# A change to a kernel

A Trainium2 kernel in Tile. Each change is traced through the code before it is run; then its result is given, and at the end why.

## The inputs

From the reference program:

~~~python
D_MODEL = 1024
BATCH = 1
SEQ = 1024
DEPTH = 1
DEC_BATCH = 1
DEC_SEQ = 64
PAST_LEN = 128
CHUNK = 64
EPS = 1e-6
ROPE_THETA = 10000.0
N_HEADS_A = 8
N_KV_A = 2
GROUP_A = N_HEADS_A // N_KV_A
HD_A = 64
D_ATT_A = N_HEADS_A * HD_A
D_KV_A = N_KV_A * HD_A
N_IDX_HEADS = 8
D_IDX = 32
D_QIDX = N_IDX_HEADS * D_IDX
IDX_SCALE = (N_IDX_HEADS * D_IDX) ** -0.5
TOPK_MAX = 256
Q_BLOCK = 128
POOL_WINDOWS = (2, 4, 8, 16)
N_POOL_GROUPS = 4
POOL_GROUP = 128
D_POOL = N_POOL_GROUPS * POOL_GROUP
POOL_HIST = 15
N_MEM = 256
N_HEADS_M = 4
HD_M = 128
D_MEM_ATT = N_HEADS_M * HD_M
N_BRANCH = 3
D_FF = -(-(8 * D_MODEL) // (3 * 256)) * 256
IN_WIDTHS = (D_ATT_A, D_KV_A, D_KV_A, D_QIDX, D_IDX, N_IDX_HEADS, D_POOL, D_MEM_ATT, N_BRANCH * D_MODEL)
D_IN = D_ATT_A + 2 * D_KV_A + D_QIDX + D_IDX + N_IDX_HEADS + D_POOL + D_MEM_ATT + N_BRANCH * D_MODEL
kernel_name = 'hybrid_dsa_pool_memory_streaming_step'
_drawn_inputs = setup_inputs
def setup_inputs(seed: int = 0) -> dict:
    key = jax.random.key(seed)
    ks = jax.random.split(key, 32)
    f32 = jnp.float32
    L = DEPTH
    def nrm(k, shape, scale):
        return jax.random.normal(k, shape, f32) * scale
    def gain(k, shape):
        return 1.0 + 0.1 * jax.random.normal(k, shape, f32)
    return {
        'x_prompt': nrm(ks[0], (BATCH, SEQ, D_MODEL), 1.0),
        'x_sample': nrm(ks[1], (DEC_BATCH, DEC_SEQ, D_MODEL), 1.0),
        'mem_prompt': nrm(ks[2], (BATCH, N_MEM, D_MODEL), 1.0),
        'cache_a_k': nrm(ks[3], (L, DEC_BATCH, PAST_LEN, N_KV_A, HD_A), 1.0),
        'cache_a_v': nrm(ks[4], (L, DEC_BATCH, PAST_LEN, N_KV_A, HD_A), 1.0),
        'cache_idx_k': nrm(ks[5], (L, DEC_BATCH, PAST_LEN, D_IDX), 1.0),
        'cache_pool': nrm(ks[6], (L, DEC_BATCH, POOL_HIST, D_POOL), 1.0),
        'cache_mem_k': nrm(ks[7], (L, DEC_BATCH, N_MEM, N_HEADS_M, HD_M), 1.0),
        'cache_mem_v': nrm(ks[8], (L, DEC_BATCH, N_MEM, N_HEADS_M, HD_M), 1.0),
        'g_mix': gain(ks[9], (L, D_MODEL)),
        'w_in': nrm(ks[10], (L, D_MODEL, D_IN), D_MODEL ** -0.5),
        'g_qa': gain(ks[11], (L, HD_A)),
        'g_ka': gain(ks[12], (L, HD_A)),
        'g_kidx': gain(ks[13], (L, D_IDX)),
        'g_qm': gain(ks[14], (L, HD_M)),
        'g_mem': gain(ks[15], (L, D_MODEL)),
        'w_mem_kv': nrm(ks[16], (L, D_MODEL, 2 * D_MEM_ATT), D_MODEL ** -0.5),
        'g_km': gain(ks[17], (L, HD_M)),
        'w_pool': nrm(ks[18], (L, N_POOL_GROUPS, POOL_GROUP, POOL_GROUP), POOL_GROUP ** -0.5),
        's_pool': gain(ks[19], (L, D_POOL)),
        'w_oa': nrm(ks[20], (L, D_ATT_A, D_MODEL), D_ATT_A ** -0.5),
        'w_ob': nrm(ks[21], (L, D_POOL, D_MODEL), D_POOL ** -0.5),
        'w_om': nrm(ks[22], (L, D_MEM_ATT, D_MODEL), D_MEM_ATT ** -0.5),
        'w_out': nrm(ks[23], (L, D_MODEL, D_MODEL), D_MODEL ** -0.5),
        'g_ffn': gain(ks[24], (L, D_MODEL)),
        'w_gate': nrm(ks[25], (L, D_MODEL, D_FF), D_MODEL ** -0.5),
        'w_up': nrm(ks[26], (L, D_MODEL, D_FF), D_MODEL ** -0.5),
        'w_down': nrm(ks[27], (L, D_FF, D_MODEL), D_FF ** -0.5),
    }
def setup_inputs(seed=0):
    import zlib
    import numpy as np
    out = dict(_drawn_inputs(seed))
    spreads = {}
    factors = {'g_qa': 4.926, 'g_qm': 8.0}
    for name, (base, spread) in spreads.items():
        noise = np.random.default_rng([zlib.crc32(name.encode()), seed]).standard_normal(out[name].shape)
        drawn = base * np.exp(spread * noise) if base else spread * noise
        out[name] = jnp.asarray(drawn.astype(out[name].dtype))
    for name, factor in factors.items():
        out[name] = (out[name] * factor).astype(out[name].dtype)
    return out
~~~

## The kernel

This version passes the check below. Parts that the changes do not touch are left out, as marked.

~~~python
from contextlib import ExitStack
import concourse.bass as bass
import concourse.tile as tile
from concourse import mybir
from concourse._compat import with_exitstack
from concourse.masks import make_identity
F32 = mybir.dt.float32
F32R = mybir.dt.float32r
AF = mybir.ActivationFunctionType
OP = mybir.AluOpType
AX = mybir.AxisListType
PSUM = bass.MemoryType.PSUM
DRAM = bass.MemoryType.DRAM
D = 1024
KT = D // 128
SEQ = 1024
DEC = 64
PAST = 128
T = SEQ + DEC
NB = 9
TS = [(b * 128, min(128, T - b * 128)) for b in range(NB)]
CH = [(0, 364), (364, 362), (726, 362)]
OCH = [(0, 384), (384, 384), (768, 320)]
SETS = [(0, 512), (512, 576)]
ACH = [(0, 256), (256, 256), (512, 288), (800, 288)]
EPS = 1e-6
HA, HDA = 8, 64
HI, DI = 8, 32
IDX_SCALE = (HI * DI) ** -0.5
NF = 2816 // 128
NP = NF // 2
NEG = -1e30
FPT, FSG = 3, 2
ACT_SEL = (3, 5, 7)
DVE_SEL = (8, 2, 4, 6)
INADM = -3.0e38
F16 = mybir.dt.float16
I32 = mybir.dt.int32
WINDOWS = (2, 4, 8, 16)
@with_exitstack
def encoder_step(ctx: ExitStack, tc: tile.TileContext, a: dict, o: list):
    nc = tc.nc
    V, A, G, PE, SP = nc.vector, nc.scalar, nc.gpsimd, nc.tensor, nc.sync
    const = ctx.enter_context(tc.tile_pool(name="const", bufs=1))
    wp = ctx.enter_context(tc.tile_pool(name="wp", bufs=1))
    wl = ctx.enter_context(tc.tile_pool(name="wl", bufs=1))
    dram = ctx.enter_context(tc.tile_pool(name="dram", bufs=1, space=DRAM))
    ps1_c = tc.tile_pool(name="ps1", bufs=1, space=PSUM)
# ... lines 49 to 51 left out
    ident = const.tile([128, 128], F32, name="ident")
    make_identity(nc, ident)
    ident_r = const.tile([128, 128], F32R, name="ident_r")
    V.tensor_copy(ident_r, ident)
    mone = const.tile([128, 1], F32, name="mone")
    V.memset(mone, -1.0)
    mhalf = const.tile([128, 8], F32, name="mhalf")
    V.memset(mhalf, -0.5)
    def bcast_row(dst, src, off, n):
        SP.dma_start(dst, bass.AP(tensor=src.tensor, offset=src.offset + off, ap=[[0, 128], [1, n]]))
    def col(name, src, n):
        t = const.tile([128, n], F32, name=name)
        SP.dma_start(t, src.rearrange("(c p) -> p c", p=128))
        return t
    def mm(dt=F32):
        return psum[0].tile([128, 512], dt, name="mm", tag="mm", bufs=n_mm[0])
    n_tr = [2]
    def tr(dt=F32):
        return psum[0].tile([128, 1024], dt, name="tr", tag="tr", bufs=n_tr[0])
    def lo_of(lo, src, hi):
        V.tensor_tensor(lo, src, hi.bitcast(F32), op=OP.subtract)
    turn = [0]
    third = [0]
    def round_hi(hi, src):
        turn[0] += 1
        if third[0] and (turn[0] % 2 or third[0] > 1):
            A.copy(hi, src)
        else:
            G.tensor_scalar(hi, src, 1.0, 1.0, op0=OP.mult, op1=OP.mult)
    def split_tiles():
        return [wl.tile([128, 1024], F32R, name=nm, tag=nm, bufs=2) for nm in ("whi", "wlo")]
    def wblock(src, shape, raw=None, hl_=None):
        n = 1
        for s in shape:
            n *= s
        letters = "abc"[:len(shape)]
        pat = f"p ({' '.join(letters)}) -> p {' '.join(letters)}"
        kw = {l: s for l, s in zip(letters, shape)}
        raw = (raw_tile() if raw is None else raw)[:, :n]
        hi, lo = [t[:, :n] for t in (hl_ or split_tiles())]
        SP.dma_start(raw.rearrange(pat, **kw), src)
        round_hi(hi, raw)
        lo_of(lo, raw, hi)
        return hi.rearrange(pat, **kw), lo.rearrange(pat, **kw)
    def matmul3(ps, pairs):
        n = len(pairs) * 3
        i = 0
        for lh, ll, rh, rl in pairs:
            for l, r in ((lh, rh), (lh, rl), (ll, rh)):
                PE.matmul(ps, l, r, start=i == 0, stop=i == n - 1)
                i += 1
    def rstd(r, ss, inv):
        G.tensor_scalar(r, ss, inv, EPS, op0=OP.mult, op1=OP.add)
        G.tensor_tensor(r, r, mhalf[:r.shape[0], :r.shape[1]], op=OP.pow)
    def transpose_split(src, n, hi, lo):
        for g in range(0, KT, 4):
            ps = mm()
            for k in range(4):
                PE.transpose(ps[:, k * 128:k * 128 + n], src[:n, (g + k) * 128:(g + k + 1) * 128], ident[:n, :n])
            pv = ps.rearrange("p (k t) -> p k t", t=128)[:, :, :n]
            A.copy(hi[:, g:g + 4], pv)
            lo_of(lo[:, g:g + 4], pv, hi[:, g:g + 4])
    def row_norm(pool, xt, n, g):
        h = pool.tile([128, D], F32, name="h", tag="h", bufs=2)
        ss = pool.tile([128, 1], F32, name="ss", tag="ss", bufs=3)
        A.activation(h[:n], xt[:n], AF.Square, accum_out=ss[:n])
        r = pool.tile([128, 1], F32, name="rs", tag="rs", bufs=3)
        rstd(r[:n], ss[:n], 1.0 / D)
        V.scalar_tensor_tensor(h[:n], xt[:n], r[:n], g[:n], op0=OP.mult, op1=OP.mult)
        return h
    def rope(pool, out, src, n, heads, hd, C, S):
        half = hd // 2
        sz = heads * hd
        t1 = pool.tile([128, 288], F32, name="rope1", tag="rope1", bufs=1)[:n, :sz].rearrange("p (h d) -> p h d", h=heads)
        t2 = pool.tile([128, 288], F32, name="rope2", tag="rope2", bufs=1)[:n, :sz].rearrange("p (h d) -> p h d", h=heads)
        V.tensor_tensor(t1, src, C[:n, None, :].to_broadcast([n, heads, hd]), op=OP.mult)
        V.tensor_tensor(t2[:, :, :half], src[:, :, half:], S[:n, None, :half].to_broadcast([n, heads, half]), op=OP.mult)
        V.tensor_tensor(t2[:, :, half:], src[:, :, :half], S[:n, None, half:].to_broadcast([n, heads, half]), op=OP.mult)
        V.tensor_tensor(out, t1, t2, op=OP.add)
    def token_major(w, b, n_out):
        t0, n = TS[b]
        ps = mm()[:n, :n_out]
        matmul3(ps, [(hh[:, k, t0:t0 + n], hl[:, k, t0:t0 + n], w[0][:, k], w[1][:, k]) for k in range(KT)])
        return ps
    def tm_weights(pool, src, n, bufs=1):
        hi = pool.tile([128, KT, n], F32R, name="tmhi", tag="tmhi", bufs=bufs)
        lo = pool.tile([128, KT, n], F32R, name="tmlo", tag="tmlo", bufs=bufs)
        step = 1024 // n
        for k0 in range(0, KT, step):
            k1 = min(KT, k0 + step)
            raw = wp.tile([128, 1024], F32, name="raw", tag="raw", bufs=3)[:, :(k1 - k0) * n]
            raw = raw.rearrange("p (k j) -> p k j", j=n)
            SP.dma_start(raw, src[:, k0:k1])
            round_hi(hi[:, k0:k1], raw)
            lo_of(lo[:, k0:k1], raw, hi[:, k0:k1])
        return hi, lo
    def chunks_of(n):
        return [(0, n)] if n <= 512 else [(0, n // 2), (n // 2, n // 2)]
    def bank_view(ps, n):
        c = chunks_of(n)
        return ps.rearrange("p (c x) -> p c x", x=512)[:, :len(c), :c[0][1]]
    def as_view(t, n):
        return t.rearrange("p (c x) -> p c x", x=chunks_of(n)[0][1])
    side_m = dram.tile([KT, 2, 128, T], F32, name="side_m")
    side_a = dram.tile([KT, 2, 128, T], F32, name="side_a")
    gate_b = dram.tile([KT, 128, T], F32, name="gate_b")
    q_a = dram.tile([T, 512], F32, name="q_a")
    q_m = dram.tile([T, 512], F32, name="q_m")
    k_t = dram.tile([128, 2, 2, SEQ + PAST + DEC], F32, name="k_t")
    v_a = dram.tile([T, 128], F32, name="v_a")
    mem_k = dram.tile([256, 512], F32, name="mem_k")
    mem_v = dram.tile([256, 512], F32, name="mem_v")
    def xrows(b):
        return a["x_prompt"][b * 128:(b + 1) * 128] if b < 8 else a["x_sample"]
    def raw_tile():
        return wp.tile([128, 1024], F32, name="raw", tag="raw", bufs=3)
    def head_norm(pool, ps, n, heads, hd, out):
        junk = pool.tile([128, 128], F32, name="hjunk", tag="hjunk", bufs=1)
        ss = pool.tile([128, heads], F32, name="hss", tag="hss", bufs=2)
        for h in range(heads):
            A.activation(junk[:n, :hd], ps[:, h * hd:(h + 1) * hd], AF.Square, accum_out=ss[:n, h:h + 1])
        r = pool.tile([128, heads], F32, name="hr", tag="hr", bufs=2)
        rstd(r[:n], ss[:n], 1.0 / hd)
        pv = ps.rearrange("p (h d) -> p h d", h=heads)
        V.tensor_tensor(out, pv, r[:n, :, None].to_broadcast([n, heads, hd]), op=OP.mult)
    def gate_block(w, xh_, xl_, ps):
        matmul3(ps, [(w[0][:, k], w[1][:, k], xh_[:, k], xl_[:, k]) for k in range(KT)])
    sel_c = tc.tile_pool(name="sel", bufs=1, side="right")
    sel = sel_c.__enter__()
    nkey = [128 * (b + 1) for b in range(8)] + [PAST + DEC]
    score = [sel.tile([128, nkey[b]], F32, name=f"score{b}") for b in range(NB)]
    hpool_c = tc.tile_pool(name="hpool", bufs=1, side="right")
    fil = hpool = hpool_c.__enter__()
    hh = hpool.tile([128, KT, T], F32R, name="hh")
    hl = hpool.tile([128, KT, T], F32R, name="hl")
    def fraw():
        return fil.tile([128, 1024], F32, name="fraw", tag="fraw", bufs=1)
    def fgate(f):
        return wblock(a["w_gates"][f], (KT, 128), fraw())
    def fps(cn):
        return psum[0].tile([128, 512], F32, name="fl", tag="fl", bufs=n_fl[0])[:, :cn]
    def fsig(w, c0, cn):
        ps = fps(cn)
        gate_block(w, hh[:, :, c0:c0 + cn], hl[:, :, c0:c0 + cn], ps)
        sg = fil.tile([128, 384], F32, name="fsg", tag="fsg", bufs=FSG)[:, :cn]
        A.activation(sg, ps, AF.Tanh, scale=0.5)
        return sg
    first = []
    ip_c = tc.tile_pool(name="idx", bufs=1)
    ip = ip_c.__enter__()
    with tc.tile_pool(name="xphase", bufs=1) as xp:
        gmix = xp.tile([128, D], F32, name="gmix")
        for b in range(NB):
            t0, n = TS[b]
            xt = xp.tile([128, D], F32, name="xt", tag="xt", bufs=2) if b % 2 else raw_tile()
# ... lines 207 to 209 left out
            junk = xp.tile([128, D], F16, name="xjunk", tag="xjunk", bufs=1)
            ss = xp.tile([128, 1], F32, name="ss", tag="ss", bufs=3)
            A.activation(junk[:n], xt[:n], AF.Square, accum_out=ss[:n])
            r = xp.tile([128, 1], F32, name="rs", tag="rs", bufs=3)
            rstd(r[:n], ss[:n], 1.0 / D)
            V.scalar_tensor_tensor(xt[:n], xt[:n], r[:n], gmix[:n], op0=OP.mult, op1=OP.mult)
            transpose_split(xt, n, hh[:, :, t0:t0 + n], hl[:, :, t0:t0 + n])
            if b in (0, 2):
                first.append(fgate(8 + len(first)))
    gqm_c = col("gqm_c", a["g_qm"], 1)
    gffn_c = col("gffn_c", a["g_ffn"], 8)
    spool_c = col("spool_c", a["s_pool"], 4)
    V.tensor_scalar(spool_c, spool_c, 0.5, None, op0=OP.mult)
    if True:
        cosi = ip.tile([128, NB, DI], F32, name="cosi")
        sini = ip.tile([128, NB, DI], F32, name="sini")
        SP.dma_start(cosi, a["cos_i"].rearrange("(b p) d -> p b d", p=128))
        SP.dma_start(sini, a["sin_i"].rearrange("(b p) d -> p b d", p=128))
        gk = ip.tile([128, DI], F32, name="gk")
        bcast_row(gk, a["g_kidx"], 0, DI)
        w = tm_weights(ip, a["w_idx"], 296)
        kstack = ip.tile([128, SEQ + PAST + DEC], F32R, name="kstack")
        def stack_key(src, n, c0):
            k4 = ip.tile([128, 4, DI], F32R, name="k4", tag="k4", bufs=2)
            A.copy(k4[:n, 0:2], src[:, None, :].to_broadcast([n, 2, DI]))
            V.tensor_tensor(k4[:n, 2:4], src[:, None, :].to_broadcast([n, 2, DI]),
                            k4[:n, 0:2].bitcast(F32), op=OP.subtract)
            ps = mm(F32R)
            PE.transpose(ps[:, :n], k4[:n].rearrange("p s d -> p (s d)"), ident_r[:n, :n])
            A.copy(kstack[:, c0:c0 + n], ps[:, :n])
        ck = ip.tile([128, DI], F32, name="ck")
        SP.dma_start(ck, a["cache_idx_k"])
        stack_key(ck, 128, SEQ)
        def idx_proj(b):
            t0, n = TS[b]
            ps = token_major(w, b, 296)
            junk = ip.tile([128, DI], F32, name="junk", tag="junk", bufs=1)
            ss = ip.tile([128, 1], F32, name="ss", tag="ss", bufs=2)
            A.activation(junk[:n], ps[:, 256:288], AF.Square, accum_out=ss[:n])
            r = ip.tile([128, 1], F32, name="r", tag="r", bufs=2)
            rstd(r[:n], ss[:n], 1.0 / DI)
            qk = ip.tile([128, 9, DI], F32, name="qk", tag="qk", bufs=2)
            A.copy(qk[:n, :8].rearrange("p h d -> p (h d)"), ps[:, :256])
            V.scalar_tensor_tensor(qk[:n, 8], ps[:, 256:288], r[:n], gk[:n], op0=OP.mult, op1=OP.mult)
            wv = ip.tile([128, HI], F32, name="wv", tag="wv", bufs=4)
            A.mul(wv[:n], ps[:, 288:296], IDX_SCALE)
            qr = ip.tile([128, 9, DI], F32, name="qr", tag="qr", bufs=3)
# ... lines 257 to 259 left out
        def idx_trans(b, qr, wv):
# ... lines 261 to 264 left out
            q4 = ip.tile([128, HI, 4, DI], F32R, name="q4", tag="q4", bufs=1)
# ... lines 266 to 269 left out
            qt = ip.tile([128, HI, 128], F32R, name="qt", tag="qt", bufs=2)
# ... lines 271 to 276 left out
        def idx_scores(b, qt, wv):
# ... lines 278 to 280 left out
            for h in range(HI):
                rl = ip.tile([128, 1024], F32, name="rl", tag="rl", bufs=2)
# ... lines 283 to 300 left out
    with tc.tile_pool(name="mem", bufs=1) as mp:
        gmem = mp.tile([128, D], F32, name="gmem")
        bcast_row(gmem, a["g_mem"], 0, D)
        gkm = mp.tile([128, 128], F32, name="gkm")
        bcast_row(gkm, a["g_km"], 0, 128)
        mh = mp.tile([128, KT, 256], F32R, name="mh")
        ml = mp.tile([128, KT, 256], F32R, name="ml")
        for i in range(2):
            xt = raw_tile()
            SP.dma_start(xt, a["mem_prompt"][i * 128:(i + 1) * 128])
            h = row_norm(mp, xt, 128, gmem)
            transpose_split(h, 128, mh[:, :, i * 128:(i + 1) * 128], ml[:, :, i * 128:(i + 1) * 128])
        for c in range(4):
            w = tm_weights(mp, a["w_mem_kv"][c], 256)
            for i in range(2):
# ... lines 316 to 319 left out
                kv = mp.tile([128, 2, 128], F32, name="kv", tag="kv", bufs=2)
# ... lines 321 to 330 left out
    bp_c = tc.tile_pool(name="bmix", bufs=1)
    bp = bp_c.__enter__()
    bh = bp.tile([128, 4, T], F32R, name="bh")
    bl = bp.tile([128, 4, T], F32R, name="bl")
    if True:
        W0 = 15 + SEQ + 15
        E_ = W0 + DEC
        phl_c = tc.tile_pool(name="phl", bufs=1)
        phl = phl_c.__enter__()
        pwh = phl.tile([128, 4, 128], F32R, name="pwh")
        pwl = phl.tile([128, 4, 128], F32R, name="pwl")
        with tc.tile_pool(name="pool", bufs=1) as pp:
            fix = pp.tile([128, 4, 16], F32, name="fix")
            SP.dma_start(fix, bass.AP(tensor=a["fix"].tensor, offset=a["fix"].offset, ap=[[0, 128], [16, 4], [1, 16]]))
            hist = raw_tile()
            SP.dma_start(hist[:15, :512], a["cache_pool"])
            hc = pp.tile([128, 4, 15], F32, name="hc")
# ... lines 348 to 350 left out
            A.copy(hc, ps[:, :64].rearrange("p (g t) -> p g t", g=4)[:, :, :15])
            pwr = raw_tile()[:, :512]
            SP.dma_start(pwr.rearrange("p (g j) -> p g j", g=4), a["w_pool"])
            round_hi(pwh.rearrange("p g j -> p (g j)"), pwr)
            lo_of(pwl.rearrange("p g j -> p (g j)"), pwr, pwh.rearrange("p g j -> p (g j)"))
            def pooled(g, ph, pl):
                for c0, cn in CH:
                    c1 = c0 + cn
                    ps = mm()[:, :cn]
                    matmul3(ps, [(pwh[:, g], pwl[:, g], ph[:, c0:c1], pl[:, c0:c1])])
                    A.activation(bh[:, g, c0:c1], ps, AF.Copy, scale=spool_c[:, g:g + 1])
                    V.scalar_tensor_tensor(bl[:, g, c0:c1], ps, spool_c[:, g:g + 1], bh[:, g, c0:c1].bitcast(F32),
                                           op0=OP.mult, op1=OP.subtract)
            wait = []
            for g, win in enumerate(WINDOWS):
                wts = [pp.tile([128, 1024], F32R, name=nm, tag=nm, bufs=1) for nm in ("uhi", "ulo")]
                wh, wlo = wblock(a["w_ub"][g], (KT, 128), None, wts)
                e = pp.tile([128, E_], F32, name="e", tag="e", bufs=1)
                V.memset(e[:, 0:15], 0.0)
                G.tensor_scalar(e[:, 15 + SEQ:W0], hc[:, g], 1.0, 1.0, op0=OP.mult, op1=OP.mult)
                for c0, cn in CH:
                    ps = mm()
                    gate_block((wh, wlo), hh[:, :, c0:c0 + cn], hl[:, :, c0:c0 + cn], ps[:, :cn])
                    m = min(cn, SEQ - c0)
                    A.copy(e[:, 15 + c0:15 + c0 + m], ps[:, :m])
# ... lines 376 to 382 left out
                tails = pp.tile([16, 2, 128], F32, name="tails", tag="tails", bufs=1)
# ... lines 384 to 387 left out
                while step < win:
                    nxt = pp.tile([128, E_], F32, name="pw", tag="pw", bufs=2)
# ... lines 390 to 394 left out
                ph = phl.tile([128, T], F32R, name="ph", tag="ph", bufs=1)
                pl = phl.tile([128, T], F32R, name="pl", tag="pl", bufs=1)
# ... lines 397 to 401 left out
    with tc.tile_pool(name="qm", bufs=1) as tp:
        for half in range(2):
            w = tm_weights(tp, a["w_qm"][half], 256)
            for b in range(NB):
# ... lines 406 to 409 left out
                qn = tp.tile([128, 2, 128], F32, name="qn", tag="qn", bufs=2)
# ... lines 411 to 413 left out
    with tc.tile_pool(name="qa", bufs=1) as qp:
        cosa = qp.tile([128, NB, HDA], F32, name="cosa")
        sina = qp.tile([128, NB, HDA], F32, name="sina")
        def tables(gname, scale=None):
            SP.dma_start(cosa, a["cos_a"].rearrange("(b p) d -> p b d", p=128))
            SP.dma_start(sina, a["sin_a"].rearrange("(b p) d -> p b d", p=128))
            g1 = qp.tile([128, HDA], F32, name="g1", tag="g1", bufs=2)
            g2 = qp.tile([128, HDA], F32, name="g2", tag="g2", bufs=2)
# ... lines 422 to 430 left out
        for half in range(2):
            w = tm_weights(qp, a["w_qa"][half], 256)
            for b in range(NB):
                t0, n = TS[b]
                ps = token_major(w, b, 256)
                qn = qp.tile([128, 4, HDA], F32, name="qn", tag="qn", bufs=2)
                head_norm(qp, ps, n, 4, HDA, qn[:n])
                qr = qp.tile([128, 4, HDA], F32, name="qr", tag="qr", bufs=2)
                rope(qp, qr[:n], qn[:n], n, 4, HDA, cosa[:, b], sina[:, b])
                SP.dma_start(q_a[t0:t0 + n, half * 256:(half + 1) * 256], qr[:n].rearrange("p h d -> p (h d)"))
        def key_split(src, n):
            kd = qp.tile([128, 2, 2, 2, HDA], F32R, name="kd", tag="kd", bufs=2)
            bc = src[:, :, None, :].to_broadcast([n, 2, 2, HDA])
            A.copy(kd[:n, :, 0], bc)
            V.tensor_tensor(kd[:n, :, 1], bc, kd[:n, :, 0].bitcast(F32), op=OP.subtract)
            return kd
        def keys_t(kd, n, c0):
            ps = mm(F32R)
            for j in range(4):
                PE.transpose(ps[:, j * 128:j * 128 + n],
                             kd[:n, j // 2, j % 2].rearrange("p s d -> p (s d)"), ident_r[:n, :n])
            kt = qp.tile([128, 2, 2, 128], F32R, name="kt", tag="kt", bufs=2)
            A.copy(kt[:, :, :, :n].rearrange("p k s t -> p (k s) t"), ps.rearrange("p (j t) -> p j t", j=4)[:, :, :n])
            SP.dma_start(k_t[:, :, :, c0:c0 + n], kt[:, :, :, :n].bitcast(F32))
        kc = raw_tile()[:, :128]
        SP.dma_start(kc, a["cache_a_k"])
        last = (key_split(kc.rearrange("p (k d) -> p k d", k=2), 128), 128, SEQ)
        tables("g_ka")
        w = tm_weights(qp, a["w_kv"], 256)
        for b in range(NB):
            t0, n = TS[b]
            ps = token_major(w, b, 256)
            kn = qp.tile([128, 4, HDA], F32, name="qn", tag="qn", bufs=2)[:, :2]
            head_norm(qp, ps[:, :128], n, 2, HDA, kn[:n])
            kr = qp.tile([128, 4, HDA], F32, name="qr", tag="qr", bufs=2)
            rope(qp, kr[:n, :2], kn[:n], n, 2, HDA, cosa[:, b], sina[:, b])
            A.copy(kr[:n, 2:].rearrange("p h d -> p (h d)"), ps[:, 128:])
            kf = kr[:n, :2].rearrange("p h d -> p (h d)")
            vf = kr[:n, 2:].rearrange("p h d -> p (h d)")
            SP.dma_start(o[2][t0:t0 + n] if b < 8 else o[8], kf)
            SP.dma_start(o[3][t0:t0 + n] if b < 8 else o[9], vf)
            SP.dma_start(v_a[t0:t0 + n], vf)
            kd = key_split(kr[:n, :2], n)
            if last:
                keys_t(*last)
            last = (kd, n, t0 if b < 8 else SEQ + PAST)
        keys_t(*last)
    def fill_gate(base, dst, f0=0, f1=KT):
        for f in range(f0, f1):
            w = fgate(base + f)
            for c0, cn in CH:
                SP.dma_start(dst[f, :, c0:c0 + cn], fsig(w, c0, cn))
    def fill_ob():
        for f in range(KT):
            if f % 2 == 0:
                ow = wblock(a["w_ob"][f:f + 2].rearrange("f p k j -> p f k j"), (2, 4, 128), fraw())
            for c0, cn in CH:
                c1 = c0 + cn
                pt = fil.tile([128, 384], F32, name="fpt", tag="fpt", bufs=3)[:, :cn]
                SP.dma_start(pt, gate_b[f, :, c0:c1])
                ps = fps(cn)
                matmul3(ps, [(ow[0][:, f % 2, k], ow[1][:, f % 2, k], bh[:, k, c0:c1], bl[:, k, c0:c1]) for k in range(4)])
                V.scalar_tensor_tensor(pt, pt, 1.0, ps, op0=OP.add, op1=OP.mult)
                SP.dma_start(side_m[f, 1, :, c0:c1], pt)
    om_w, kv_p = {}, []
    def merge_bufs(src, f, c0, c1):
        t = gp.tile([128, 2, 384], F32, name="gt", tag="gt", bufs=4)[:, :, :c1 - c0]
        SP.dma_start(t, src[f, :, :, c0:c1].rearrange("s p t -> p s t"))
        return t[:, 0], t[:, 1]
    def fill_om(f, ci, other=False):
        if f not in om_w:
            raw = raw_tile()
            hi, lo = split_tiles() if f < 4 else [kv_p[0].tile([128, 1024], F32R, name=f"om{nm}{f}") for nm in "hl"]
            SP.dma_start(raw.rearrange("p (f k j) -> p f k j", f=2, k=4), a["w_om"][f:f + 2].rearrange("f p k j -> p f k j"))
            round_hi(hi, raw)
            lo_of(lo, raw, hi)
            om_w[f] = om_w[f + 1] = [t.rearrange("p (f k j) -> p f k j", f=2, k=4) for t in (hi, lo)]
        ow = om_w[f]
        c0, cn = OCH[ci]
        c1 = c0 + cn
        gt, pin = merge_bufs(side_m, f, c0, c1)
        ps = mm()[:, :cn] if other else fps(cn)
        matmul3(ps, [(ow[0][:, f % 2, k], ow[1][:, f % 2, k], bh[:, k, c0:c1], bl[:, k, c0:c1]) for k in range(4)])
        V.scalar_tensor_tensor(gt, gt, 1.0, ps, op0=OP.add, op1=OP.mult)
        G.tensor_tensor(pin, pin, gt, op=OP.add)
        SP.dma_start(side_a[f, 1, :, c0:c1], pin)
    for c0, cn in CH:
        for f, w in enumerate(first):
            SP.dma_start(gate_b[f, :, c0:c0 + cn], fsig(w, c0, cn))
    fill_gate(8, gate_b, 2, 8)
    fill_gate(16, side_m[:, 0], 0, 8)
    fill_ob()
    MS = 128 ** -0.5
    if True:
        moh, mol = bh, bl
        gp_c = tc.tile_pool(name="gp", bufs=1)
        gp = gp_c.__enter__()
        with tc.tile_pool(name="matw", bufs=1) as mp:
            def mem_softmax(ps, n):
                pv = ps[:n].rearrange("p (h m) -> p h m", h=2)
                mx = mp.tile([128, 2], F32, name="mx", tag="mx", bufs=3)[:n]
                V.tensor_reduce(mx, pv, axis=AX.X, op=OP.max)
                V.tensor_scalar(mx, mx, -MS, None, op0=OP.mult)
                ex = mp.tile([128, 2, 256], F32, name="ex", tag="ex", bufs=2)[:n]
                sm = mp.tile([128, 2], F32, name="sm", tag="sm", bufs=3)[:n]
                for h in range(2):
                    A.activation(ex[:, h], pv[:, h], AF.Exp, bias=mx[:, h:h + 1], scale=MS, accum_out=sm[:, h:h + 1])
                V.reciprocal(sm, sm)
                for h in range(2):
                    G.tensor_scalar(ex[:, h], ex[:, h], sm[:, h:h + 1], 0.5, op0=OP.mult, op1=OP.mult)
                return ex
            def probs_t(ex, n):
                pt = mm()
                for j in range(4):
                    PE.transpose(pt[:, j * 128:j * 128 + n], ex[:, j // 2, (j % 2) * 128:(j % 2) * 128 + 128], ident[:n, :n])
                return pt.rearrange("p (j t) -> p j t", j=4)[:, :, :n]
            def mem_tiles(ksrc, vsrc, half):
                cs = slice(half * 256, half * 256 + 256)
                kc = raw_tile()[:, :512].rearrange("p (i c) -> p i c", i=2)
                SP.dma_start(kc, ksrc[:, cs].rearrange("(i p) c -> p i c", p=128))
                vc = raw_tile()[:, :512].rearrange("p (i c) -> p i c", i=2)
                SP.dma_start(vc, vsrc[:, cs].rearrange("(i p) c -> p i c", p=128))
                pt = mm()
                for h in range(2):
                    for i in range(2):
                        PE.transpose(pt[:, h * 256 + i * 128:h * 256 + i * 128 + 128], kc[:, i, h * 128:(h + 1) * 128], ident)
                return pt, vc
            def queries(t0, n, half):
                qn = mp.tile([128, 256], F32, name="qn", tag="qn", bufs=2)[:n]
                SP.dma_start(qn, q_m[t0:t0 + n, half * 256:half * 256 + 256])
                ps = mm()
                for h in range(2):
                    PE.transpose(ps[:, h * n:(h + 1) * n], qn[:, h * 128:(h + 1) * 128], ident[:n, :n])
                return ps[:, :2 * n]
            for half in range(2):
                hs2 = slice(2 * half, 2 * half + 2)
                pt, vc = mem_tiles(mem_k, mem_v, half)
                kh = mp.tile([128, 512], F32R, name="kh", tag="kh", bufs=1)
                kl = mp.tile([128, 512], F32R, name="kl", tag="kl", bufs=1)
                A.copy(kh, pt)
                lo_of(kl, pt, kh)
                vh = mp.tile([128, 2, 256], F32R, name="vh", tag="vh", bufs=1)
                vl = mp.tile([128, 2, 256], F32R, name="vl", tag="vl", bufs=1)
                A.copy(vh, vc)
                lo_of(vl, vc, vh)
                def query_of(t):
                    ps = queries(t * 128, 128, half)
                    qh = mp.tile([128, 256], F32R, name="qh", tag="qh", bufs=2)
                    ql = mp.tile([128, 256], F32R, name="ql", tag="ql", bufs=2)
                    A.activation(qh, ps, AF.Copy, scale=gqm_c)
                    V.scalar_tensor_tensor(ql, ps, gqm_c, qh.bitcast(F32), op0=OP.mult, op1=OP.subtract)
                    return qh, ql
                def probs_of(qh, ql):
                    lg = mm()
                    for h in range(2):
                        hs = slice(h * 128, (h + 1) * 128)
                        ms = slice(h * 256, (h + 1) * 256)
                        matmul3(lg[:, ms], [(qh[:, hs], ql[:, hs], kh[:, ms], kl[:, ms])])
                    return mem_softmax(lg, 128)
                def values_of(t, ex, pp_):
                    i = t % 2
                    if i == 0:
                        pp_[:] = [mp.tile([128, 4, 256], F32R, name="ph", tag="ph", bufs=1),
                                  mp.tile([128, 4, 256], F32R, name="pl", tag="pl", bufs=1)]
# ... lines 595 to 610 left out
                def sample(t):
                    if t == 1:
                        pt, vc = mem_tiles(a["cache_mem_k"], a["cache_mem_v"], half)
                        kct = raw_tile()[:, :512]
                        A.copy(kct, pt)
                        sm_[:] = [vc, kct]
                    if t == 2:
                        ps = queries(SEQ, 64, half)
                        qs = mp.tile([128, 128], F32, name="qss", tag="qss", bufs=1)
# ... lines 620 to 627 left out
                    if t == 6:
                        pt = probs_t(sm_[3], 64)
                        pT = mp.tile([128, 256], F32, name="pTs", tag="qn", bufs=2).rearrange("p (j t) -> p j t", j=4)
# ... lines 631 to 650 left out
    OM_ORDER = (2, 0, 1)
# ... lines 652 to 655 left out
    kv_c = tc.tile_pool(name="kvp", bufs=1)
    kT = kv_c.__enter__().tile([128, 2, 2, SEQ + PAST + DEC], F32R, name="kT")
    def load_keys(c0, c1):
        SP.dma_start(kT[:, :, :, c0:c1].bitcast(F32), k_t[:, :, :, c0:c1])
# ... lines 660 to 664 left out
    def select(tag, tiles, on_act):
        ns = len(tiles)
        def small(name, dt=F32):
            return hpool.tile([128, ns], dt, name=f"{name}_{tag}")
        junk = hpool.tile([128, max(nkey[b] for b in tiles)], F16, name=f"junk_{tag}")
# ... lines 670 to 685 left out
        def count(bias, scale=None):
            for j, b, n, nk, k in cols:
                sc = score[b][:n]
                bj = 0.0 if bias is None else bias[:n, j:j + 1]
                sj = ssum[:n, j:j + 1]
                if on_act:
                    A.activation(junk[:n, :nk], sc, AF.Sign, bias=bj,
                                 scale=1.0 if scale is None else scale[:n, j:j + 1], accum_out=sj)
                else:
                    V.tensor_scalar(junk[:n, :nk], sc, bj, None, op0=OP.is_ge, op1=OP.add, accum_out=sj)
        def signed(b, n, j):
            V.tensor_scalar(score[b][:n], score[b][:n], sgn[:n, j:j + 1], None, op0=OP.mult)
# ... lines 698 to 748 left out
    ramp = hpool.tile([128, 1024], F16, name="ramp")
# ... lines 750 to 754 left out
    ps2_c = tc.tile_pool(name="ps2", bufs=1, space=PSUM)
    psum[0] = ps2_c.__enter__()
    n_mm[0], n_fl[0] = 2, 1
    kv2_c = tc.tile_pool(name="kvp2", bufs=1, side="right")
    kvp = kv2_c.__enter__()
    kv_p.append(kvp)
    vb = kvp.tile([128, 10, 2, 2, HDA], F32R, name="vb")
    mix_d = dram.tile([KT, 128, T], F32, name="mix_d")
    mrg = [(f, cc) for f in range(KT) for cc in (3, 0)]
    aoh, aol = bh, bl
    ORDER = (0, 2, 1, 3)
    KEYS_AT = {8: (512, SEQ)}
    with tc.tile_pool(name="att", bufs=1, side="right") as ap_:
        def wide(name):
            return ap_.tile([128, 1024], F32, name=name, tag="pr", bufs=10)
# ... lines 770 to 778 left out
        def queries_t(b):
            t0, n = TS[b]
            q = raw_tile()[:, :512].rearrange("p (h d) -> p h d", h=HA)
            ld = SP.dma_start(q[:n].rearrange("p h d -> p (h d)"), q_a[t0:t0 + n])
            if b in KEYS_AT:
                with tc.issue_after(ld.ins):
                    load_keys(*KEYS_AT[b])
            qs = ap_.tile([128, HA, 2, HDA], F32R, name="qs", tag="qs", bufs=1)
            A.copy(qs[:n, :, 0], q[:n])
            G.tensor_tensor(qs[:n, :, 1], q[:n], qs[:n, :, 0].bitcast(F32), op=OP.subtract)
            ps = tr(F32R)
            for h in range(HA):
                PE.transpose(ps[:, h * 128:h * 128 + n], qs[:n, h].rearrange("p s d -> p (s d)"), ident_r[:n, :n])
            qT = ap_.tile([128, HA, 128], F32R, name="qT", tag="qT", bufs=2)
            A.copy(qT[:, :, :n], ps.rearrange("p (h t) -> p h t", h=HA)[:, :, :n])
            return qT
        def softmax(b, kv, qT):
            n, nk, k0 = TS[b][1], nkey[b], 0 if b < 8 else SEQ
            if True:
                probs = []
                sm = ap_.tile([128, 4], F32, name="sm", tag="sm", bufs=4)[:n]
                for g in ORDER:
                    h = kv * 4 + g
                    if nk > 512:
                        lg = tr()
                    elif g in (0, 1):
                        lp = tr()
                        lg = lp[:, :512]
                    else:
                        lg = lp[:, 512:]
                    for i, (c, cn) in enumerate(chunks_of(nk)):
                        for s in range(2):
                            PE.matmul(lg[:n, i * 512:i * 512 + cn], qT[:, h, :n], kT[:, kv, s, k0 + c:k0 + c + cn],
                                      start=s == 0, stop=s == 1)
                    pr = wide("pr")[:n, :nk]
                    mx = ap_.tile([128, 1], F32, name="mx", tag="mx", bufs=4)[:n]
                    V.tensor_tensor_reduce(as_view(pr, nk), bank_view(lg, nk)[:n], as_view(score[b][:n], nk),
                                           scale=1.0, scalar=3.4e38, op0=OP.add, op1=OP.min, accum_out=mx)
                    A.activation(pr, pr, AF.Exp, bias=mx, scale=-1.0, accum_out=sm[:, len(probs):len(probs) + 1])
                    probs.append(pr)
                G.tensor_tensor(sm, sm, mone[:n].to_broadcast([n, 4]), op=OP.pow)
                for j, pr in enumerate(probs):
                    G.tensor_scalar(pr, pr, sm[:, j:j + 1], 0.5, op0=OP.mult, op1=OP.mult)
                return probs
        def values(b, kv, probs):
            t0, n = TS[b]
            nk = nkey[b]
            blocks = [(j * 128, 128, j) for j in range(nk // 128)] if b < 8 else [(0, 128, 8), (128, 64, 9)]
            if True:
                acc = psum[0].tile([128, 512], F32, name="acc", tag="acc", bufs=1)[:, :4 * n]
                nj = len(blocks)
                for ji, (c, cn, vi) in enumerate(blocks):
                    pt = mm() if rest or mrg or ji % 3 != 2 else fps(512)
                    for i in range(4):
                        PE.transpose(pt[:cn, i * n:(i + 1) * n], probs[i][:, c:c + cn], ident[:n, :n])
                    ph = ap_.tile([128, 512], F32R, name="ph", tag="ph", bufs=3)[:cn, :4 * n]
                    pl = ap_.tile([128, 512], F32R, name="pl", tag="pl", bufs=3)[:cn, :4 * n]
                    A.copy(ph, pt[:cn, :4 * n])
                    lo_of(pl, pt[:cn, :4 * n], ph)
                    vv = vb[:cn, vi, kv].rearrange("p s d -> p (s d)")
                    for i, r in enumerate((ph, pl)):
                        PE.matmul(acc, vv, r, start=ji == 0 and i == 0, stop=ji == nj - 1 and i == 1)
                ot = ap_.tile([128, 2, 256], F32, name="ot", tag="ot", bufs=1)[:, :, :2 * n]
                A.copy(ot[0:64, 0], acc[64:128, :2 * n])
                A.copy(ot[64:128, 0], acc[0:64, 2 * n:])
                V.tensor_tensor(ot[0:64, 1], acc[0:64, :2 * n], ot[0:64, 0], op=OP.add)
                V.tensor_tensor(ot[64:128, 1], acc[64:128, 2 * n:], ot[64:128, 0], op=OP.add)
                av = ot[:, 1].rearrange("p (c t) -> p c t", c=2)
                cs = slice(kv * 2, kv * 2 + 2)
                A.copy(aoh[:, cs, t0:t0 + n], av)
                G.tensor_tensor(aol[:, cs, t0:t0 + n], av, aoh[:, cs, t0:t0 + n].bitcast(F32), op=OP.subtract)
        todo = None
        for i in range(4):
            fill_om(*rest.pop(0), other=i % 3 > 0)
        def fill(upto, n=0):
            while rest and (n > 0 or OM_ORDER.index(rest[0][1]) <= upto):
                fill_om(*rest.pop(0))
                n -= 1
        oa_w = {}
        def merge_unit(f, cc):
            if f not in oa_w:
                oa_w[f] = oa_w[f + 1] = wblock(a["w_oa"][f:f + 2].rearrange("f p k j -> p f k j"), (2, 4, 128))
            ow = oa_w[f]
            c0, cn = ACH[cc]
            t = raw_tile()[:, :2 * cn].rearrange("p (s t) -> p s t", s=2)
            SP.dma_start(t, side_a[f, :, :, c0:c0 + cn].rearrange("s p t -> p s t"))
            ps = fps(cn)
            matmul3(ps, [(ow[0][:, f % 2, k], ow[1][:, f % 2, k], aoh[:, k, c0:c0 + cn], aol[:, k, c0:c0 + cn]) for k in range(4)])
            V.scalar_tensor_tensor(t[:, 0], t[:, 0], 1.0, ps, op0=OP.add, op1=OP.mult)
            G.tensor_tensor(t[:, 1], t[:, 1], t[:, 0], op=OP.add)
            SP.dma_start(mix_d[f, :, c0:c0 + cn], t[:, 1])
        def merges(n):
            for _ in range(n):
                merge_unit(*mrg.pop(0))
        AFTER = {(5, 0): 2, (5, 1): 3, (4, 0): 3, (4, 1): 3, (3, 0): 2, (3, 1): 3}
        for b in (8, 6, 7, 2, 0, 1, 5, 4, 3):
            qT = queries_t(b)
            for kv in range(2):
                probs = softmax(b, kv, qT)
                if todo:
                    fill(OM_ORDER.index(min(todo[0] // 3, 2)))
                    values(*todo)
                todo = (b, kv, probs)
                fill(-1, 1)
                merges(AFTER.get(todo[:2], 0))
        values(*todo)
    kv2_c.__exit__(None, None, None)
    kv_c.__exit__(None, None, None)
    sel_c.__exit__(None, None, None)
    ps2_c.__exit__(None, None, None)
    third[0] = 1
    yp_c = tc.tile_pool(name="yp", bufs=1, side="right")
    yp = yp_c.__enter__()
    ys = [None, yp.tile([128, KT, SETS[1][1]], F32, name="y1")]
    y_d = dram.tile([KT, 128, T], F32, name="y_d")
    mix_c, mixed = [], []
    for i in (1, 0):
        if i == 0:
            y0_c = tc.tile_pool(name="y0p", bufs=1, side="right")
            y0p = y0_c.__enter__()
            ys[0] = y0p.tile([128, KT, SETS[0][1]], F32, name="y0")
        mix_c.append(tc.tile_pool(name=f"mix{i}", bufs=1, side="right"))
        mix = mix_c[-1].__enter__()
        mixed.insert(0, [mix.tile([128, KT, SETS[i][1]], F32R, name=f"x{nm}{i}") for nm in "hl"])
    ps3_c = tc.tile_pool(name="ps3", bufs=1, space=PSUM)
    psum[0] = ctx.enter_context(ps3_c)
    n_mm[0] = 8
    for k in range(KT):
        for i, (t0, n) in enumerate(SETS):
            SP.dma_start(ys[i][:, k], a["x_t"][k][:, t0:t0 + n])
    gp_c.__exit__(None, None, None)
    row_c = tc.tile_pool(name="row", bufs=1)
    row = row_c.__enter__()
    for f in range(KT):
        sides = row.tile([128, 2, T], F32, name="side", tag="side", bufs=3)
        m0, m1 = ACH[1][0], ACH[3][0]
        SP.dma_start(sides[:, :, m0:m1], side_a[f, :, :, m0:m1].rearrange("s p t -> p s t"))
        if f % 2 == 0:
            ow = wblock(a["w_oa"][f:f + 2].rearrange("f p k j -> p f k j"), (2, 4, 128))
        for c0, c1 in ((0, m0), (m1, T)):
            SP.dma_start(sides[:, 1, c0:c1], mix_d[f, :, c0:c1])
        for cc in (2, 0, 1, 3):
            c0, cn = ACH[cc]
            c1 = c0 + cn
            gt, pin = sides[:, 0, c0:c1], sides[:, 1, c0:c1]
            if cc in (1, 2):
                ps = mm()[:, :cn]
                matmul3(ps, [(ow[0][:, f % 2, k], ow[1][:, f % 2, k], aoh[:, k, c0:c1], aol[:, k, c0:c1]) for k in range(4)])
                V.scalar_tensor_tensor(gt, gt, 1.0, ps, op0=OP.add, op1=OP.mult)
                G.tensor_tensor(pin, pin, gt, op=OP.add)
            i = int(c0 >= SETS[1][0])
            d = slice(c0 - SETS[i][0], c1 - SETS[i][0])
            A.copy(mixed[i][0][:, f, d], pin)
            lo_of(mixed[i][1][:, f, d], pin, mixed[i][0][:, f, d])
    row_c.__exit__(None, None, None)
    bp_c.__exit__(None, None, None)
    ones = yp.tile([128, 128], F32, name="ones")
    V.memset(ones, 1.0)
    def halves(i):
        t0, n = SETS[i]
        return [(t0, n // 2), (t0 + n // 2, n // 2)]
    def out_proj(i, between={}):
        t0, n = SETS[i]
        sq = y0p.tile([128, 576], F32, name="sq", tag="sq", bufs=2)
        y = ys[i]
        for f in range(KT):
            if f in between:
                between[f]()
            wo = wblock(a["w_out"][f], (KT, 128))
            for c0, cn in ([(t0, n)] if n <= 512 else halves(i)):
# ... lines 949 to 955 left out
                else:
                    s2 = y0p.tile([128, 576], F32, name="s2", tag="s2", bufs=1)[:, d0:d1]
# ... lines 958 to 960 left out
    def norm_stat(i, sq):
# ... lines 962 to 966 left out
        r = yp.tile([128, 5], F32, name="rn", tag="rn", bufs=2)[:, :len(starts)]
        V.tensor_scalar(r, pc[:, :len(starts)], 1.0 / D, EPS, op0=OP.mult, op1=OP.add)
        G.tensor_tensor(r, r, mhalf[:, :len(starts)], op=OP.pow)
        dgs = [yp.tile([128, 128], F32, name="dg", tag="dg", bufs=5) for s in starts]
        for j, dg in enumerate(dgs):
            V.tensor_scalar(dg, ident, r[:, j:j + 1], None, op0=OP.mult)
        return dgs, starts
    def norm_rows(i, dgs, starts):
        n = SETS[i][1]
        rb = yp.tile([128, 576], F32, name="rb", tag="rb", bufs=1)
        for c0 in range(0, n, 512):
            ps = mm()
            js = [j for j in range(len(starts)) if c0 <= j * 128 < c0 + 512]
            for j in js:
                s = j * 128
# ... lines 982 to 986 left out
    def combos(pool, i):
        h = SETS[i][1] // 2
        return [[pool.tile([128, 4, h], F32R, name=f"{nm}{q}") for q in range(7)] for nm in ("hi", "lo")]
    def block_sums(i, k, rb, H, sums, b12_hl=None):
        n = SETS[i][1]
        h = n // 2
        hb = [fa.tile([128, 1024], F32, name="fr", tag="fr", bufs=2) for e in range(2)]
# ... lines 994 to 1008 left out
    def pair_product(name, p, sets, outs, finish):
        raws = []
        for e in range(2):
            raw = raw_tile() if (name == "w_up") == (p >= EARLY) else fa.tile([128, 1024], F32, name="fr", tag="fr", bufs=2)
# ... lines 1013 to 1016 left out
        def wsum(eng, x, op, z):
            t = fa.tile([128, 512], F32, name="ws", tag="ws", bufs=4)
            eng.tensor_tensor(t, x, z, op=op)
            return t
        def product(dst, w, q, start, stop, then):
            if turn2[0] % 2 == 0:
                pair_w[:] = split_tiles()
            c = slice(512 * (turn2[0] % 2), 512 * (turn2[0] % 2) + 512)
            turn2[0] += 1
# ... lines 1026 to 1037 left out
        def banks():
            return {i: mm()[:, :SETS[i][1] // 2] for i in sets}
# ... lines 1040 to 1044 left out
        def add(t, ps):
            return lambda i: V.tensor_tensor(t[i], ps[i], t[i], op=OP.add)
# ... lines 1047 to 1057 left out
    def direct(p, between={}):
# ... lines 1059 to 1061 left out
        g = fu.tile([128, 2, n], F32, name="tg", tag="tg", bufs=2)
# ... lines 1063 to 1078 left out
    def hidden(p, sets):
        def out(i, nm, bufs):
            h = SETS[i][1] // 2
            return fu.tile([128, 2, 2, h], F32, name=f"{nm}{i}", tag=f"{nm}{i}", bufs=bufs)
        g = {i: out(i, "tg", 2) for i in sets}
        def gate_last(i, t, ps):
            A.activation(t, ps, AF.Silu)
            A.activation(g[i][:, 0], g[i][:, 0], AF.Silu)
            A.activation(g[i][:, 1, 1], g[i][:, 1, 1], AF.Silu)
        pair_product("w_gate", p, sets, g, gate_last)
        v = {i: out(i, "tu", 1) for i in sets}
        def up_last(i, t, ps):
            t0, n = SETS[i]
            gi, vi = g[i], v[i]
            V.tensor_tensor(gi[:, 0], vi[:, 0], gi[:, 0], op=OP.mult)
            SP.dma_start(u_d[p][0, :, t0:t0 + n], gi[:, 0].rearrange("p c t -> p (c t)"))
            V.tensor_tensor(gi[:, 1, 0], ps, gi[:, 1, 0], op=OP.mult)
            V.tensor_tensor(gi[:, 1, 1], vi[:, 1, 1], gi[:, 1, 1], op=OP.mult)
            SP.dma_start(u_d[p][1, :, t0:t0 + n], gi[:, 1].rearrange("p c t -> p (c t)"))
        pair_product("w_up", p, sets, v, up_last)
    EARLY = 2
    turn2, pair_w = [0], []
    u_d = [dram.tile([2, 128, T], F32, name=f"u{p}") for p in range(NP)]
    sq0 = out_proj(0)
    mix_c[1].__exit__(None, None, None)
    hp0_c = tc.tile_pool(name="h0", bufs=1)
    HH = [combos(hp0_c.__enter__(), 0)]
    fa_c = tc.tile_pool(name="fa", bufs=1)
    fa = fa_c.__enter__()
    b12_c = tc.tile_pool(name="b12", bufs=1)
    b12_p = b12_c.__enter__()
    b12_hl = [b12_p.tile([128, 4, 256], F32R, name=f"b12{nm}") for nm in "hl"]
    def first_sums():
        rb = norm_rows(0, *st.pop())
        for k in range(4):
            sums = [fa.tile([128, 512], F32, name="ws", tag="ws", bufs=4) for _ in range(2)]
            block_sums(0, k, rb, HH[0], [t[:, e * 256:e * 256 + 256] for t in sums for e in range(2)], b12_hl)
# ... lines 1116 to 1120 left out
    hp1_c = tc.tile_pool(name="h1", bufs=1)
    HH.append(combos(hp1_c.__enter__(), 1))
    third[0] = 2
    fu_c = tc.tile_pool(name="fu0", bufs=1, side="right")
    fu = fu_c.__enter__()
    def second_sums(k, rb):
        block_sums(1, k, rb, HH[1], [fa.tile([128, 512], F32, name="ws", tag="ws", bufs=4) for e in range(4)])
# ... lines 1128 to 1133 left out
    dn_c = tc.tile_pool(name="dn", bufs=1, side="right")
    dn = dn_c.__enter__()
    fu_c = tc.tile_pool(name="fu", bufs=1, side="right")
# ... lines 1137 to 1144 left out
    late_c = tc.tile_pool(name="late", bufs=1)
    late = late_c.__enter__()
    for c0, cn in CH:
        acc = [mm()[:, :cn] for f in range(KT)]
        for kb in range(NF):
# ... lines 1150 to 1152 left out
            uf = up_.tile([128, 364], F32, name="uf", tag="uf", bufs=nb)[:, :cn]
            SP.dma_start(uf, u_d[p][e, :, c0:c0 + cn])
            wh, wlo = wblock(a["w_down"][kb], (KT, 128), *(() if first_kb else (
                late.tile([128, 1024], F32, name="raw2", tag="raw2", bufs=4),
                [late.tile([128, 1024], F32R, name=nm, tag=nm, bufs=4) for nm in ("wh2", "wl2")])))
            uh, ul = [up_.tile([128, 364], F32R, name=nm, tag=nm, bufs=nb)[:, :cn] for nm in ("uh", "ul")]
# ... lines 1159 to 1163 left out
        for f in range(KT):
            yt = late.tile([128, 364], F32, name="yt", tag="yt", bufs=12)[:, :cn]
# ... lines 1166 to 1170 left out
_OUTS = [(1, 1024, 1024), (1, 64, 1024), (1, 1, 1024, 2, 64), (1, 1, 1024, 2, 64), (1, 1, 1024, 32), (1, 1, 15, 512),
         (1, 1, 256, 4, 128), (1, 1, 256, 4, 128), (1, 1, 64, 2, 64), (1, 1, 64, 2, 64), (1, 1, 64, 32), (1, 1, 15, 512)]
_FLAT = [(KT, 128, T), None, (1024, 128), (1024, 128), (1024, 32), (15, 512),
         (256, 512), (256, 512), (64, 128), (64, 128), (64, 32), (15, 512)]
def _rope_tables(np, half):
    inv = np.float32(10000.0) ** (-np.arange(half, dtype=np.float32) / np.float32(half))
    pos = np.concatenate([np.arange(SEQ), PAST + np.arange(DEC), np.zeros(NB * 128 - T, np.int64)]).astype(np.float32)
    ang = pos[:, None] * inv[None, :].astype(np.float32)
    c, s = np.cos(ang), np.sin(ang)
    return np.concatenate([c, c], 1).astype(np.float32), np.concatenate([-s, s], 1).astype(np.float32)
def kernel(**inputs):
# ... lines 1182 to 1185 left out
    def cols(w, n):
        k, m = w.shape
        return w.reshape(k // 128, 128, m // n, n).transpose(2, 1, 0, 3)
# ... lines 1189 to 1214 left out
    for name, v in arr.items():
        v = np.ascontiguousarray(v)
        arrays[f"in_{name}_dram"] = v
        aps[name] = nc.dram_tensor(f"in_{name}_dram", v.shape, mybir.dt.from_np(v.dtype), kind="ExternalInput").ap()
    outs = [nc.dram_tensor(f"out_{i}_dram", s, F32, kind="ExternalOutput").ap() if s else None for i, s in enumerate(_FLAT)]
# ... lines 1220 to 1226 left out
~~~

## The check

Each version is built for the chip and then run in the instruction-level simulator with its race detector on. The run must end, and the outputs must be finite and agree with the reference within bounds. A version can fail by a data race, a semaphore race, a deadlock, NaN or inf, wrong values, a read of memory that it has not written, or a refusal by the build. The simulator fills memory that was never written with NaN and refuses most reads of bytes that still belong to an earlier tile. Tile gives a tile its slot at its first write; tiles of one tag take their slots in the order in which the code first writes them, while other ready work may be reordered; a deadlock over slots is found when the kernel is built.

## Change 1, to the kernel above

~~~diff
--- before.py
+++ after.py
@@ -500,7 +500,7 @@
     def fill_om(f, ci, other=False):
         if f not in om_w:
             raw = raw_tile()
-            hi, lo = split_tiles() if f < 4 else [kv_p[0].tile([128, 1024], F32R, name=f"om{nm}{f}") for nm in "hl"]
+            hi, lo = split_tiles() if f < 4 else [kv_p[0].tile([128, 1024], F32R, name=f"om{nm}{f}", tag=f"om{nm}{f}", bufs=1) for nm in "hl"]
             SP.dma_start(raw.rearrange("p (f k j) -> p f k j", f=2, k=4), a["w_om"][f:f + 2].rearrange("f p k j -> p f k j"))
             round_hi(hi, raw)
             lo_of(lo, raw, hi)
@@ -855,12 +855,14 @@
                 fill_om(*rest.pop(0))
                 n -= 1
         oa_w = {}
+        MS_TAGS = [f"om{nm}{f}" for f in (4, 6) for nm in "hl"]
         def merge_unit(f, cc):
             if f not in oa_w:
                 oa_w[f] = oa_w[f + 1] = wblock(a["w_oa"][f:f + 2].rearrange("f p k j -> p f k j"), (2, 4, 128))
             ow = oa_w[f]
             c0, cn = ACH[cc]
-            t = raw_tile()[:, :2 * cn].rearrange("p (s t) -> p s t", s=2)
+            tag = MS_TAGS[len(mrg) % 4]
+            t = kvp.tile([128, 1024], F32, name="ms", tag=tag, bufs=1)[:, :2 * cn].rearrange("p (s t) -> p s t", s=2)
             SP.dma_start(t, side_a[f, :, :, c0:c0 + cn].rearrange("s p t -> p s t"))
             ps = fps(cn)
             matmul3(ps, [(ow[0][:, f % 2, k], ow[1][:, f % 2, k], aoh[:, k, c0:c0 + cn], aol[:, k, c0:c0 + cn]) for k in range(4)])
@@ -870,7 +872,7 @@
         def merges(n):
             for _ in range(n):
                 merge_unit(*mrg.pop(0))
-        AFTER = {(5, 0): 2, (5, 1): 3, (4, 0): 3, (4, 1): 3, (3, 0): 2, (3, 1): 3}
+        AFTER = {(5, 0): 1, (5, 1): 3, (4, 0): 3, (4, 1): 3, (3, 0): 3, (3, 1): 3}
         for b in (8, 6, 7, 2, 0, 1, 5, 4, 3):
             qT = queries_t(b)
             for kv in range(2):
@@ -879,7 +881,7 @@
                     fill(OM_ORDER.index(min(todo[0] // 3, 2)))
                     values(*todo)
                 todo = (b, kv, probs)
-                fill(-1, 1)
+                fill(-1 if b != 5 else 2, 1)
                 merges(AFTER.get(todo[:2], 0))
         values(*todo)
     kv2_c.__exit__(None, None, None)
~~~

### Trace

1. Hunks in order.
 - fill_om: the four tiles for f = 4 and f = 6 get explicit tags omh4, oml4, omh6, oml6 with bufs=1 in kvp.
 - merge_unit: the staging tile `t` moves from the `raw` tag (3 slots) to kvp, F32 [128, 1024], tag `MS_TAGS[len(mrg) % 4]`.
 - AFTER: (5, 0) goes from 2 to 1 and (3, 0) from 2 to 3.
 - Loop: `fill(-1, 1)` becomes `fill(2, 1)` when b is 5.

2. Do the shared tags fit? An om tile is [128, 1024] F32R and the ms tile [128, 1024] F32, both 4096 bytes per partition. Four tags with one slot each equal the four tiles that kvp already held, so kvp does not grow. The widest use is `[:, :2 * cn]` with cn = 288, which is 576 of 1024 elements. Tag names agree: the om tags use an even f, because the weight load covers `f:f+2` and `om_w[f + 1]` is set with it.

3. Can a merge tile take a slot while an om tile has readers still to come? `om_w[4]` is cached and read for every chunk ci, so a merge issued before the last fill_om with f of 4 to 7 would close a cycle on that slot, because that fill_om stands behind the merge on the one-slot fl bank. The lines that build `rest` (652 to 655) are left out, so the count below supposes 24 units in OM_ORDER, eight per ci.

4. Running the loop on that count:
 - Five units pop before it. (8,0) leaves 6 popped.
 - (8,1) has todo (8,0); 8//3 = 2, index 0, which brings 8, and one more makes 9.
 - (6,0), (6,1), (7,0), (7,1), (2,0) give 10 to 14.
 - (2,1) has todo (2,0), index(0) = 1, which brings 16, then 17.
 - (0,0), (0,1), (1,0), (1,1) give 18 to 21.
 - (5,0): the fill before values(1,1) adds nothing, since ci = 1 has index 2. Then `fill(2, 1)` runs: `OM_ORDER.index(rest[0][1]) <= 2` is true for every ci, so the remaining three units, f = 5, 6, 7, all pop.
 
 `merges(1)` follows on the next line. The drain is complete whatever order `rest` had, so every read of the om tiles precedes the first ms tile. With the old `fill(-1, 1)`, f = 6 and 7 would still have been pending here; the loop hunk removes that cycle.

5. Does draining early read a bh that values has overwritten? `aoh, aol = bh, bl`, and ci = 1 covers tokens 384 to 767, blocks 3 to 5. values(5, 0) first runs at (5,1), after the drain. The blocks written by then, 8, 6, 7, 2, 0, 1, lie outside that range. Early draining moves these reads further ahead of the overwrite.

6. Merge counts: 1+3+3+3+3+3 = 16, matching `mrg` = 8 × 2. `pop(0)` happens before the call, so the first unit sees len 15, tag index 3, oml6; the next see 14 (omh6), 13 (oml4), 12 (omh4); the fifth sees 11 and returns to oml6; the last sees 0, omh4. After (3,0), 13 are done in both versions and (3,1) takes 3, so `if rest or mrg` stays true in values up to the same final call.

7. Are the merge inputs ready at (5,0)? cc = 3 is tokens 800 to 1087 (blocks 6, 7, 8) and cc = 0 is 0 to 255 (blocks 0, 1). values(1,1) is traced just above in that iteration. The side_a rows for plane 1 come from fill_om with ci 2 and 0, and those units have popped. Plane 0 is written in lines not printed, but nothing about the first merge has moved earlier than (5,0).

8. Could one slot per tag stall for ever? Unit 5's load into oml6 needs unit 1's final `SP.dma_start(mix_d...)`, which was issued earlier and depends only on unit 1's matmuls, its DVE op and its GpSimd add. The fl bank has one slot and is freed by the DVE op of the preceding unit. whi/wlo slots held by om_w[0] and om_w[2] lose their last reader in the drain, before wblock asks for one. Every edge points backwards in code order.

9. Operands: `t` stays in SBUF, so the GpSimd add touches no PSUM, and the DVE op has `ps` as its only PSUM input, the limit that the Trainium skill's PSUM page gives. No F32R matmul reads an ms tile. `kvp` is entered before merge_unit runs and closed after `values(*todo)`.

10. No fault stands. The riskiest new access is the first ms load into oml6 after its weight readers; `fill(-1 if b != 5 else 2, 1)` places all of those readers before it. The forecast is a pass.

Verdict before the run: it passes the check (chance of passing: 91 in 100).

### Result

The version passed the check. It also gave the right result on a Trainium2 chip.

## Why change 1 passed

A near version deadlocked:

~~~text
DeadlockException: Deadlock detected!
Tile ms_9961 (needed by I-9962, InstDMACopy from kernel.py::866) is waiting for a slot of tag 'oml6' of pool 'kvp2' (bufs=1); all of that tag's slots are held by oml6_8563.
Tile ms_9979 (needed by I-9980, InstDMACopy from kernel.py::866) is waiting for a slot of tag 'omh6' of pool 'kvp2' (bufs=1); all of that tag's slots are held by omh6_8562.
Tile ms_10359 (needed by I-10360, InstDMACopy from kernel.py::866) is waiting for a slot of tag 'oml4' of pool 'kvp2' (bufs=1); all of that tag's slots are held by ms_10149.
[cut]
~~~

From that version to this one:

~~~diff
--- before.py
+++ after.py
@@ -873,5 +873,5 @@
             for _ in range(n):
                 merge_unit(*mrg.pop(0))
-        AFTER = {(5, 0): 2, (5, 1): 3, (4, 0): 3, (4, 1): 3, (3, 0): 2, (3, 1): 3}
+        AFTER = {(5, 0): 1, (5, 1): 3, (4, 0): 3, (4, 1): 3, (3, 0): 3, (3, 1): 3}
         for b in (8, 6, 7, 2, 0, 1, 5, 4, 3):
             qT = queries_t(b)
@@ -882,5 +882,5 @@
                     values(*todo)
                 todo = (b, kv, probs)
-                fill(-1, 1)
+                fill(-1 if b != 5 else 2, 1)
                 merges(AFTER.get(todo[:2], 0))
         values(*todo)
~~~

The easiest break is slot sharing. The first merge tile takes `MS_TAGS[15 % 4]`, oml6, a tag with one slot, and `om_w[6]` keeps the weight tile there until the last `fill_om` with f of 6 or 7.

The line that keeps it right is `fill(-1 if b != 5 else 2, 1)`, which stands just before `merges(...)`. In the (5, 0) trip every index in `OM_ORDER` is at most 2, so `rest` empties and all om readers precede the first merge.

The near version had `fill(-1, 1)` there, one unit per trip. Its message shows ms_9961 waiting on oml6 held by oml6_8563, and ms_9979 waiting on omh6 held by omh6_8562. The om6 tiles still had readers to come. The remaining fills stood after the merge in code order, likely stuck behind it on the one-slot `fl` tag. The oml4 wait names another merge tile, ms_10149, as holder; this fits f = 4 and 5 being finished by then.

The rule that a tile waits for its tag's slot, with tiles of one tag first written in code order, comes from the check's text and the message.

The trace in hindsight. The forecast was right. Steps 3 and 4 decided it: the om tiles must lose their readers before the first merge, and the new fill call empties `rest`. The near run fits their claim that "f = 6 and 7 would still have been pending": its message shows both om6 tiles still holding their slots.

Two statements in step 8 are false. "lose their last reader in the drain": by step 4's own count the drain holds f = 5, 6, 7, while `om_w[0]` and `om_w[2]` are last read by units 17 to 20, ending in trip (1,0). "depends only on unit 1's matmuls, its DVE op and its GpSimd add" omits the load of `t` from `side_a`. Neither alters the outcome.

The count of 24 units rests on left-out lines; that the drain is complete does not. The pass settles the slot order and the unprinted writers of plane 0.

To carry over. When staging tiles reuse one-slot tags of cached weights, check that every reader of those weights is written in code order before the first staging tile, counting the loop trip by trip.
